# A change to a kernel

A Trainium2 kernel in raw Bass. Each change is traced through the code before it is run; then its result is given, and at the end why.

## The inputs

From the reference program:

~~~python
D_MODEL = 1024
BATCH = 1
SEQ = 256
DEPTH = 1
GRID_W = 64
CTX_LEN = 256
N_HEADS = 8
N_KV_HEADS = 2
HEAD_DIM = 128
ROPE_THETA = 10000.0
Q_BLOCK = 128
CONV_DIM = 512
CONV_WIDTH = 31
FFN_DIM = 2816
FFN_CONV_WIDTH = 3
EPS = 1e-6
Q_DIM = N_HEADS * HEAD_DIM
KV_DIM = N_KV_HEADS * HEAD_DIM
IN_DIM = Q_DIM + 2 * KV_DIM + 2 * CONV_DIM + 2 * D_MODEL
SPLITS = (Q_DIM, Q_DIM + KV_DIM, Q_DIM + 2 * KV_DIM, Q_DIM + 2 * KV_DIM + 2 * CONV_DIM)
CHUNK = 64
HEAD_DIM_2 = 64
H_SB = 8
H_CH = 8
W_SB = H_SB * HEAD_DIM_2
W_CH = H_CH * HEAD_DIM_2
MIX_WIDTH = W_SB + W_CH
LOOKBACK = 8
BAND = (LOOKBACK + 1) * CHUNK
REL_CLIP = 128
D_FF = 2816
PLE_DIM = 256
NEG_INF = -1e30
_drawn_inputs = setup_inputs
def setup_inputs(seed=0):
    out = dict(first_inputs(seed))
    for name, value in second_inputs(seed + 1).items():
        if name != "x":
            out[name + "_2"] = value
    return out
def setup_inputs(seed=0):
    import zlib
    import numpy as np
    out = dict(_drawn_inputs(seed))
    spreads = {}
    factors = {'ctx': 3.254,
     'norm1_g': 8.0,
     'q_norm_g': 8.0,
     'k_norm_g': 8.0,
     'conv_dw_b': 6.132,
     'conv_ln_g': 23.648,
     'conv_ln_b': 23.872,
     'norm2_g': 6.739,
     'ffn_dw_b': 8.0,
     'rel_bias_2': 7.431,
     'g_ffn2_pre_2': 2.803,
     'g_ffn2_post_2': 4.09,
     'g_ple_post_2': 3.073}
    for name, (base, spread) in spreads.items():
        noise = np.random.default_rng([zlib.crc32(name.encode()), seed]).standard_normal(out[name].shape)
        drawn = base * np.exp(spread * noise) if base else spread * noise
        out[name] = __import__('jax').numpy.asarray(drawn.astype(out[name].dtype))
    for name, factor in factors.items():
        out[name] = (out[name] * factor).astype(out[name].dtype)
    return out
~~~

## The kernel

This version passes the check below. Parts that the changes do not touch are left out, as marked.

~~~python
from contextlib import ExitStack
import numpy as np
import concourse.bass as bass
from concourse import mybir
P = 128
D = 1024
KD = D // P
T = 256
TT = T // P
HD = 128
NH = 8
NKV = 2
CD = 512
# ... lines 14 to 18 left out
F = 2816
KF = F // P
NPAIR = KF // 2
H2 = 8
HD2 = 64
W2 = H2 * HD2
EPS = 1e-6
CH = 2048
NR = 4
SC = 3 * P
GH = 4
# ... lines 30 to 38 left out
_n = 0
for _name, _rows in VROWS:
# ... lines 41 to 52 stand in the diff
        STAGES.append((f"pv{_h - 1}", 0, 1))
    _turn = []
    for _ in range(MOD_PER_HEAD[_h]):
        _block, _k = MOD_BLOCKS[1 + len(MOD_AT) // KD], len(MOD_AT) % KD
# ... lines 57 to 65 left out
STAGES += [("qa", 2, 2), ("ka", 2, 2), ("va", 2, 2), ("qb", 2, 2), ("stick0", 0, 1), ("kb", 2, 2),
# ... lines 67 to 74 stand in the diff
for _name, _nc, _na in STAGES:
    SPLIT[_name], ACC[_name] = _s, len(BANK)
# ... lines 77 to 83 left out
    for _ in range(_na):
        BANK.append(_free)
# ... lines 86 to 92 stand in the diff
USED = []
_u = 0
# ... lines 95 to 101 stand in the diff
            _u += 1
            USED.append(("chunk_used", _u))
        elif _name in TOKEN_STAGES:
# ... lines 105 to 111 left out
FREED = {}
def _freed(stage, sem, first):
# ... lines 114 to 121 stand in the diff
    FREED[ACC["u"] + _j] = ("conv_in", _j // 2 + 1)
# ... lines 123 to 126 left out
for _j in range(4):
# ... lines 128 to 131 left out
for _n in range(3):
    for _j in range(22):
        FREED[ACC[f"up{_n}"] + _j] = ("h_full", NPAIR * _n + _j // 2 + 1)
for _n, _name in enumerate(("down1", "wout2", "down2")):
    _freed(_name, "f_y", 4 * _n + 1)
for _n, _name in enumerate(("qa", "ka", "qb", "kb")):
# ... lines 138 to 140 left out
for _n in range(2):
    _freed(f"stick{_n}", "stick_o", _n + 1)
    _freed(f"band{_n}", "band_o", _n + 1)
# ... lines 144 to 151 stand in the diff
sc_ready nm_ready p_exp p_rec p_scaled pt_ps pt_done a_hi a_lo g_raw g_sig yb_done ya_done mg_full mg_hi mg_lo
# ... lines 153 to 157 left out
def build(nc, a):
    ctx = ExitStack()
    with ctx:
        def sb(name, shape, dt=F32, where=ctx):
            return where.enter_context(nc.sbuf_tensor(name, shape, dt))
        raw = [sb(f"raw{i}", [P, CH]) for i in range(NR)]
        whi = [sb(f"whi{i}", [P, CH], F32R) for i in range(NR)]
        wlo = [sb(f"wlo{i}", [P, CH], F32R) for i in range(NR)]
        X = sb("X", [P, TT, D])
        XN = sb("XN", [P, TT, D])
        FULL = sb("FULL", [P, KD, T])
        xhi = sb("x_hi", [P, KD, T], F32R)
        xlo = sb("x_lo", [P, KD, T], F32R)
        consts = sb("consts", [P, C_END])
        vt = sb("vt", [P, 3, P])
        sct = sb("sct", [P, KD, 32])
        modv = sb("modv", [P, 16, 2])
        mod2 = sb("mod2", [P, 32])
        gainA = sb("gainA", [P, 3, KD])
        small = sb("small", [P, 160])
        ss, ri = small[:, 0:2], small[:, 2:4]
        fss, fri = small[:, 4:6], small[:, 6:8]
        qss, qri = small[:, 8:40], small[:, 40:72]
# ... lines 181 to 183 left out
        minus_half = small[:, 136:137]
# ... lines 185 to 198 stand in the diff
        ph1.close()
# ... lines 200 to 207 left out
        qk2t = [sb(f"qk2_{n}", [P, H2 // 2, T], F32, ph3) for n in ("qa", "ka", "qb", "kb")]
# ... lines 209 to 211 left out
        ph3.close()
# ... lines 213 to 224 stand in the diff
        def accb(i):
            return acc[:, BANK[i], :]
        def half(buf, t):
            flat = buf[:, :, :].rearrange("p a b -> p (a b)")
# ... lines 229 to 276 stand in the diff
                kind.append(("mod_used", mods))
# ... lines 278 to 284 left out
        block = ctx.enter_context(nc.Block())
        @block.sync
        def _(sp):
            def slot_free(c):
# ... lines 289 to 311 stand in the diff
                    pair_load(q // 2, q)
                with sp.Fori(1, 5) as m:
                    for q in range(4):
                        sp.wait_ge(s["lo_done"], SPLIT[name] + 4 * m + q - NR + 1)
# ... lines 316 to 320 left out
        def _(pool):
            n_chain = [0]
            def chain(ins):
                n_chain[0] += 1
                ins.then_inc(s["pool_chain"], 1)
                pool.wait_ge(s["pool_chain"], n_chain[0])
# ... lines 327 to 330 left out
            chain(pool.memset(conv_x[:, :, T + PAD:T + 2 * PAD], 0.0))
# ... lines 332 to 338 stand in the diff
                for t in range(TT):
                    pool.tensor_tensor(rope[:, w, t * HD:(t + 1) * HD], g_,
                                       consts[:, C_COS + t * HD:C_COS + (t + 1) * HD], ALU.mult)
                    chain(pool.tensor_tensor(
                        rope[:, w + 1, t * HD:(t + 1) * HD].rearrange("p (i two) -> p i two", two=2), gsw,
                        consts[:, C_SIN + t * HD:C_SIN + (t + 1) * HD].rearrange("p (i two) -> p i two", two=2),
                        ALU.mult))
# ... lines 346 to 368 stand in the diff
                return v.rearrange("p (k n) -> p k n", n=1).broadcast_to([P, v.shape[1], T])
# ... lines 370 to 446 left out
        def _(pe):
            def chunk_ready(n):
                pe.wait_ge(s["lo_done"], n + 1)
# ... lines 450 to 454 left out
            def product(out, xh, xl, wh, wl, x_stationary, start, stop):
                if x_stationary:
                    pe.matmul(out, xh, wh, start=start, stop=False)
                    pe.matmul(out, xh, wl, start=False, stop=False)
                    return pe.matmul(out, xl, wh, start=False, stop=stop)
                pe.matmul(out, wh, xh, start=start, stop=False)
                pe.matmul(out, wh, xl, start=False, stop=False)
                return pe.matmul(out, wl, xh, start=False, stop=stop)
# ... lines 463 to 472 left out
            def tiles_stage(si, i, xh=xhi, xl=xlo, kt=KD, banks=1, n=None):
                chunk_ready(si)
                for b in range(banks):
# ... lines 476 to 482 stand in the diff
                        k_ready(c)
                def multiply(c, x, order):
                    w = [r[(si0 + c) % NR][:, :].rearrange("p (k n) -> p k n", k=kt) for r in (whi, wlo)]
                    xh, xl, t = stats[x]
                    for k, b in order:
# ... lines 488 to 490 left out
                        mm = product(accb(i0 + x * nb + b), xh[:, kk, t * P:(t + 1) * P],
                                     xl[:, kk, t * P:(t + 1) * P], w[0][:, k, b * 512:(b + 1) * 512],
                                     w[1][:, k, b * 512:(b + 1) * 512], True, kk == 0, kk == total - 1)
# ... lines 494 to 499 stand in the diff
                    ready(c)
                    for x in range(len(stats)):
                        mm = multiply(c, x, by_row)
# ... lines 503 to 508 stand in the diff
                    if x == 0:
                        ready(chunks - 1)
                    multiply(chunks - 1, x, by_bank)
            def mod_chunk(block, k, c):
                i = MOD_ACC[block]
                pe.wait_ge(landed[c % NR], 16 * (c // NR + 1))
                if k == 0:
                    bank_free(i)
                for b in range(MB):
                    mm = pe.matmul(acc[32 * b:32 * b + 32, MOD_BANK, :], sct[:, k, :],
# ... lines 519 to 525 stand in the diff
                mm.then_inc(s["mod_ps"], 1)
            def transpose_tokens(n, source, ready="xn_ready", first=None, tiles=range(KD)):
                for t in range(TT):
                    pe.wait_ge(s[ready], (TT * n if first is None else first) + t + 1)
                    for k in tiles:
                        mm = pe.transpose(tp[:, k // 2, (k % 2) * T + t * P:(k % 2) * T + (t + 1) * P],
                                          source[:, t, k * P:(k + 1) * P], ident)
# ... lines 533 to 547 stand in the diff
                if u >= 4:
                    pe.wait_ge(s["q_t"], u - 3)
# ... lines 550 to 565 stand in the diff
            for j in range(2, 4):
                rope_transposes(4 + j)
            def scores(h):
                for t in range(TT):
                    if h == 0:
                        pe.wait_ge(s["q_t"], 8)
# ... lines 572 to 639 left out
                tiles_stage(SPLIT["convout"] + j, ACC["convout"] + 2 * j, cvt_hi, cvt_lo, KC, 2)
# ... lines 641 to 645 left out
            token_stage(SPLIT["wout"], ACC["wout"], 4, 2, 2, x_tiles, KD,
                        lambda c: pe.wait_ge(s["mg_lo"], c + 1))
# ... lines 648 to 729 left out
            token_stage(SPLIT["va"], ACC["va"], 2, 4, 1, x_tiles, KD)
# ... lines 731 to 738 left out
            token_stage(SPLIT["vb"], ACC["vb"], 2, 4, 1, x_tiles, KD)
# ... lines 740 to 785 left out
            token_stage(SPLIT["wout2"], ACC["wout2"], 4, 2, 2, x_tiles, KD, mixer_ready)
# ... lines 787 to 801 left out
            token_stage(SPLIT["gate"], ACC["gate"], 4, 2, 2, x_tiles, KD, lambda c: x_ready(7, c))
        @block.scalar
        def _(act):
# ... lines 805 to 811 left out
            def splits_to(n):
                while n_split[0] < min(n, N_SPLIT):
                    si = n_split[0]
                    c = chunk_of[si]
                    split(si % NR, c % NR, 16 * (c // NR + 1), USED[si - NR] if si >= NR else None)
                    n_split[0] += 1
            def bank_ready(i):
                act.wait_ge(s["acc_ready"], i + 1)
            def x_hi(n, gain, shift, dst, banks=range(4)):
                for b in banks:
                    act.wait_ge(s["xt_ps"], 4 * n + b + 1)
                    if gain is None:
                        ins = act.copy(dst[:, 2 * b:2 * b + 2, :], tp[:, b, :].rearrange("p (k n) -> p k n", k=2))
                    else:
                        for k in (2 * b, 2 * b + 1):
# ... lines 827 to 860 stand in the diff
                    act.wait_ge(s["q_ss"], u)
                if v_tile is not None:
                    act.copy(V[:, v_tile, :], accb(i)[:, NKV * HD:2 * NKV * HD]).then_inc(s["v_done"], 1)
                for h in range(heads):
                    ins = act.activation(half(XN, 3)[:, h * HD:(h + 1) * HD], accb(i)[:, h * HD:(h + 1) * HD],
                                         ACT.Square, accum_out=qss[:, 4 * u + h:4 * u + h + 1])
                ins.then_inc(s["q_ss"], 1)
            def unit_out(u):
                act.wait_ge(s["q_tps"], u + 1)
                if u < 4:
                    b, t = u // 2, u % 2
                    dst = QT[:, 4 * b:4 * b + 4, t * P:(t + 1) * P]
                    ps = tp[:, u % 4, :].rearrange("p (h n) -> p h n", h=4)
                else:
                    t = (u - 4 + 2) % 4
# ... lines 876 to 893 stand in the diff
# ... lines 894 to 897 left out
            def pv_hi(h):
                bank_ready(ACC[f"pv{h}"])
                act.copy(side_hi[:, h, :], accb(ACC[f"pv{h}"])[:, 0:T]).then_inc(s["a_hi"], 1)
# ... lines 901 to 1103 left out
        def _(dve):
            n_split, n_chain, n_shift = [0], [0], [0]
            def chain(ins):
                n_chain[0] += 1
                ins.then_inc(s["dve_chain"], 1)
                dve.wait_ge(s["dve_chain"], n_chain[0])
# ... lines 1110 to 1114 left out
            def splits_to(n):
                while n_split[0] < min(n, N_SPLIT):
                    si = n_split[0]
                    split(si % NR, chunk_of[si] % NR, si + 1)
                    n_split[0] += 1
# ... lines 1120 to 1124 left out
            def scale_tokens(n, t, source):
                dve.wait_ge(s["ri_ready"], TT * n + t + 1)
                dve.tensor_scalar(XN[:, t, :], source[:, t, :], ri[:, t:t + 1], None, ALU.mult)\
                    .then_inc(s["xn_ready"], 1)
            def norm_tile(n, t, sem, value):
                dve.wait_ge(s[sem], value)
                mean_square(t, X, ss, "ss_ready")
# ... lines 1132 to 1138 stand in the diff
                        continue
                    dst = dl if shift is None else FULL
                    for k in (2 * b, 2 * b + 1):
                        ins = dve.scalar_tensor_tensor(dst[:, k, :], tp[:, b, (k % 2) * T:(k % 2 + 1) * T],
                                                       gain[:, k:k + 1], dh[:, k, :], ALU.mult, ALU.subtract)
                    if shift is not None:
                        ins.then_inc(s["shift_dve"], 1)
                        dve.wait_ge(s["shift_dve"], n_shift[0] + 1)
                        n_shift[0] += 1
                        for k in (2 * b, 2 * b + 1):
                            ins = dve.tensor_scalar(dl[:, k, :], FULL[:, k, :], shift(k), None, ALU.add)
                    ins.then_inc(s["xlo"], 1)
            dve.memset(sct[:, :, :], 0.0).then_inc(s["sct_zero"], 1)
            def mod_row(block):
                bank_ready(MOD_ACC[block])
# ... lines 1154 to 1182 stand in the diff
                def by_head(v):
# ... lines 1184 to 1188 left out
                dve.wait_ge(s["q_ri"], u + 1)
# ... lines 1190 to 1201 left out
                for h in range(heads):
                    ins = dve.tensor_tensor(
                        t2[:, h * HD:(h + 1) * HD].rearrange("p (i two) -> p i two", two=2),
                        qn[:, h * HD:(h + 1) * HD].rearrange("p (i two) -> p i two", two=2)[:, :, ::-1],
                        rope[:, kind_ + 1, t * HD:(t + 1) * HD].rearrange("p (i two) -> p i two", two=2), ALU.mult)
# ... lines 1207 to 1216 stand in the diff
                                  accb(ACC["u"] + 2 * j).rearrange("p (q n) -> p q n", q=2),
# ... lines 1218 to 1223 stand in the diff
            splits_to(SPLIT["g2"] + 2)
# ... lines 1225 to 1306 left out
            for j in range(4):
# ... lines 1308 to 1314 left out
                    .then_inc(s["mg_full"], 1)
# ... lines 1316 to 1322 stand in the diff
                for b in range(2):
                    i = ACC[name] + 2 * t + b
                    bank_ready(i)
                    dve.tensor_tensor(XN[:, t, b * 512:(b + 1) * 512], accb(i), bc[:, gate, b * 512:(b + 1) * 512],
                                      ALU.mult).then_inc(s["res_y"], 1)
                dve.wait_ge(s["res_y"], first + 2 * t + 2)
                dve.tensor_tensor(X[:, t, :], X[:, t, :], XN[:, t, :], ALU.add).then_inc(s[sem], 1)
# ... lines 1330 to 1523 left out
def constants():
# ... lines 1525 to 1539 left out
        k[:, C_SIN + t * HD:C_SIN + (t + 1) * HD] = sin
# ... lines 1541 to 1546 stand in the diff
            np.asarray(inputs["conv_dw_w"]).reshape(TAPS * KC, P),
# ... lines 1548 to 1550 left out
    for r, rows in enumerate(tall):
        out[:, r, 0:len(rows)] = rows.T
    return out
SHAPES = {"x": (T, D), "ctx": (T, D), "c": (D,), "c_ctx": (D,), "w_mod": (D, 6 * D), "b_mod": (6 * D,),
# ... lines 1555 to 1563 left out
def kernel(**inputs):
# ... lines 1565 to 1567 left out
    arrays = {name: np.ascontiguousarray(inputs[name]).reshape(shape) for name, shape in SHAPES.items()}
# ... lines 1569 to 1574 stand in the diff
    aps = {name: nc.dram_tensor(f"in_{name}", v.shape, mybir.dt.from_np(v.dtype), kind="ExternalInput").ap()
# ... lines 1576 to 1580 left out
~~~

## The check

Each version is built for the chip and then run in the instruction-level simulator with its race detector on. The run must end, and the outputs must be finite and agree with the reference within bounds. A version can fail by a data race, a semaphore race, a deadlock, NaN or inf, wrong values, a read of memory that it has not written, or a refusal by the build. The simulator fills memory that was never written with NaN and refuses most reads of bytes that still belong to an earlier tile. The race detector takes semaphore waits and drains, with what follows from them, as order. Queue order serves between TensorE's matmuls and transposes, except in the row-tile case below; on another engine it does not order a compute instruction's write after an earlier compute instruction's read, whatever the distance. It also counts as data races, when nothing orders them, two engines on one PSUM bank and 32-partition quadrant, reads included; two matmuls from different row tiles of one tiling mode into one bank and quadrant; and two Pool instructions in which different Q7 cores both read or both write the same 16 partitions, the cores being counted from each operand's start partition. A wait on an engine's compute instruction covers its earlier compute instructions. Most reads of SBUF or PSUM bytes last written under another tensor's name are refused, padding included.

## Change 1, to the kernel above

~~~diff
--- before.py
+++ after.py
@@ -41,12 +41,12 @@
     VAT[_name] = _n
     _n += _rows
 assert _n <= P
-C_ID, C_TRI, C_NEG, C_AVG, C_COS, C_SIN, C_SEL, C_END = 0, 128, 256, 384, 512, 768, 1024, 1032
+C_ID, C_SEL, C_SUM, C_FIRST, C_TRI, C_NEG, C_AVG, C_COS, C_SIN, C_END = 0, 128, 136, 138, 138, 266, 394, 522, 778, 1034
 MOD_BLOCKS = ("modA", "modB", "modC")
 MB, MW = 4, 512
 MOD_BANK = 3
 MOD_PER_HEAD = (1, 1, 2, 2, 2, 2, 3, 3)
-STAGES = [("modA", KD, 1), ("q", 4, 4), ("u", 4, 4), ("kv", 2, 4), ("g0", 1, 1), ("g1", 1, 1)]
+STAGES = [("q", 4, 4), ("u", 4, 4), ("kv", 2, 4), ("g0", 1, 1), ("g1", 1, 1)]
 MOD_AT = []
 for _h in range(NH):
     if _h:
@@ -67,8 +67,6 @@
            ("vb", 2, 2), ("stick1", 0, 1), ("band0", 0, 1), ("band1", 0, 1), ("wout2", 4, 4),
            ("up2", 22, 22), ("proj", 1, 0), ("down2", 11, 4), ("gate", 4, 4)]
 STREAM = [(_name, _j) for _name, _nc, _ in STAGES for _j in range(_nc)]
-STREAM.remove(("q", 0))
-STREAM.insert(STREAM.index(("modA", KD - 1)), ("q", 0))
 POS = {_chunk: _c for _c, _chunk in enumerate(STREAM)}
 SPLIT, ACC, BANK = {}, {}, []
 _s = _free = 0
@@ -86,7 +84,8 @@
         _free = (_free + 1) % _banks
 N_SPLIT = _s
 MOD_DONE = {_block: max(_h for _h, _b, _ in MOD_AT if _b == _block) for _block in MOD_BLOCKS[1:]}
-MOD_ACC = {"modA": ACC["modA"], "modB": ACC[f"modB.{KD - 1}"], "modC": ACC[f"modC.{KD - 1}"]}
+MOD_N = {"modB": KD + 1, "modC": KD + 2}
+MOD_ACC = {"modB": ACC[f"modB.{KD - 1}"], "modC": ACC[f"modC.{KD - 1}"]}
 def before_in_bank(i):
     return next((n for n in range(i - 1, -1, -1) if BANK[n] == BANK[i]), None)
 TOKEN_STAGES = ("q", "kv", "wout", "down0", "down1", "va", "vb", "wout2", "down2", "gate")
@@ -95,7 +94,7 @@
 for _name, _nc, _na in STAGES:
     if _name.startswith("mod"):
         continue
-    _runs = 2 if _name == "q" else 1
+    _runs = 1
     for _j in range(_nc):
         _per = _nc // _runs
         if _name == "proj":
@@ -114,8 +113,8 @@
     n = {st[0]: st[2] for st in STAGES}[stage]
     for j in range(n):
         FREED[ACC[stage] + j] = (sem, first + j)
-for _j, _name in enumerate(MOD_BLOCKS):
-    FREED[MOD_ACC[_name]] = ("mod_out", _j + 1)
+for _name in MOD_BLOCKS[1:]:
+    FREED[MOD_ACC[_name]] = ("mod_out", MOD_N[_name])
 _freed("q", "q_norm", 1)
 _freed("kv", "q_norm", 5)
 for _j in range(4):
@@ -144,8 +143,41 @@
 _freed("gate", "gate_s", 1)
 for _name in ("wout", "down0", "down1", "wout2", "down2", "gate"):
     assert BANK[ACC[_name]] % 2 == 0, _name
-SEMS = """hi_done lo_done mod_used mod_row mod_ps chunk_used acc_ready const_in vec_in x_in ctx_in p_in gain_in table_in
-sct_zero silu_c mod_out affine1 affine1c tables
+U0, G0 = NH * HD + 2 * NKV * HD, NH * HD + 2 * NKV * HD + 2 * CD
+def square(w, c0):
+    return (w, 0, 8, c0, 256)
+def deep(w, r, c0):
+    return (w, r, 4, c0, 512)
+def wide(w, r):
+    return (w, r, 2, 0, D)
+SOURCE = {"q": [wide("w_in", 2 * r) for r in range(4)],
+          "kv": [deep("w_in", 4 * r, NH * HD) for r in range(2)],
+          "u": [square("w_in", U0 + CD * h + 256 * j) for j in range(2) for h in range(2)],
+          "convout": [deep("w_conv_out", 0, 512 * j) for j in range(2)],
+          "wout": [wide("w_out", 2 * r) for r in range(4)],
+          "qa": [square("w_in_2", 256 * j) for j in range(2)],
+          "ka": [square("w_in_2", W2 + 256 * j) for j in range(2)],
+          "va": [deep("w_in_2", 4 * r, 2 * W2) for r in range(2)],
+          "qb": [square("w_in_2", 3 * W2 + 256 * j) for j in range(2)],
+          "kb": [square("w_in_2", 4 * W2 + 256 * j) for j in range(2)],
+          "vb": [deep("w_in_2", 4 * r, 5 * W2) for r in range(2)],
+          "wout2": [wide("w_out_2", 2 * r) for r in range(4)],
+          "proj": [wide("w_ple_proj_2", 0)],
+          "gate": [wide("w_ple_gate_2", 2 * r) for r in range(4)]}
+for _j in range(NH):
+    SOURCE[f"g{_j}"] = [square("w_in", G0 + 256 * _j)]
+for _b, _name in enumerate(MOD_BLOCKS[1:]):
+    for _k in range(KD):
+        SOURCE[f"{_name}.{_k}"] = [("w_mod", _k, 1, (_b + 1) * MB * MW, MB * MW)]
+for _j in range(4):
+    SOURCE[f"attnout{_j}"] = [square("w_attn_out", 256 * _j)]
+for _n, (_gate, _up) in enumerate(((("w_up", 0), ("w_up", F)), (("w_ffn1_gate_2", 0), ("w_ffn1_up_2", 0)),
+                                   (("w_ffn2_gate_2", 0), ("w_ffn2_up_2", 0)))):
+    SOURCE[f"up{_n}"] = [square(w, c0 + 256 * _j) for _j in range(NPAIR) for w, c0 in (_gate, _up)]
+for _n, _name in enumerate(("w_down", "w_ffn1_down_2", "w_ffn2_down_2")):
+    SOURCE[f"down{_n}"] = [wide(_name, 2 * r) for r in range(11)]
+SEMS = """hi_done lo_done mod_used mod_row mod_ps chunk_used acc_ready const_in rest_in vec_in x_in ctx_in p_in gain_in table_in
+sct_zero silu_c moda_ps xt_in x0_hi x0_lo mod_out affine1 tables
 ss_ready ri_ready xn_ready xt_ps shift_dve xhi xlo
 q_ss v_done q_ri q_norm q_rot q_tps q_t
 glu_sig conv_in conv_out conv_dve ln_mean ln_c ln_sq ln_var ln_ve ln_r ln_diag ln_bc ln_n ln_y ln_hi ln_lo
@@ -185,14 +217,17 @@
         fss2 = small[:, 140:144]
         lnv = small[:, 138:140]
         modrow = sb("modrow", [P, MW])
+        ph0 = ExitStack()
+        early = [sb(f"early{i}", [P, CH], F32, ph0) for i in range(4)]
+        ph0.close()
         ph1 = ExitStack()
         QT = sb("QT", [P, NH, T], F32, ph1)
         KT = sb("KT", [P, NKV, 2 * T], F32, ph1)
         V = sb("V", [P, 4, NKV * HD], F32, ph1)
+        side_hi = sb("side_hi", [P, KD, T], F32R, ph1)
+        side_lo = sb("side_lo", [P, KD, T], F32R, ph1)
         G = sb("G", [P, 16, T], F32, ph1)
         conv_x = sb("conv_x", [P, KC, T + 2 * PAD], F32, ph1)
-        side_hi = sb("side_hi", [P, KD, T], F32R, ph1)
-        side_lo = sb("side_lo", [P, KD, T], F32R, ph1)
         cvt_hi = sb("cvt_hi", [P, KC, T], F32R, ph1)
         cvt_lo = sb("cvt_lo", [P, KC, T], F32R, ph1)
         rope = G[:, 8:13, :]
@@ -213,12 +248,15 @@
         acc = ctx.enter_context(nc.psum_tensor("acc", [P, NR, 512], F32))
         tp = ctx.enter_context(nc.psum_tensor("tp", [P, 4, 512], F32))
         s = {n: ctx.enter_context(nc.semaphore(n)) for n in SEMS}
+        early_in = [ctx.enter_context(nc.semaphore(f"early_in{i}")) for i in range(4)]
         landed = [ctx.enter_context(nc.semaphore(f"landed{i}")) for i in range(NR)]
         ident = consts[:, C_ID:C_ID + P]
         negtri = consts[:, C_TRI:C_TRI + P]
         negone = consts[:, C_NEG:C_NEG + P]
         avg = consts[:, C_AVG:C_AVG + P]
         pick = consts[:, C_SEL:C_SEL + 2 * MB]
+        pick_sum = consts[:, C_SUM:C_SUM + 2]
+        CTX = G[:, 0:8, :].rearrange("p (t k) n -> p t (k n)", t=TT)
         def vec(name, n, off=0):
             at = VAT[name] + off
             return vt[:, 0, at:at + n]
@@ -229,48 +267,12 @@
             return flat[:, t * 512:(t + 1) * 512]
         full2 = FULL[:, :, :].rearrange("p a b -> p (a b)")
         xn2 = XN[:, :, :].rearrange("p a b -> p (a b)")
-        def cols(w, k, c0, n):
-            return w[0:k * P, c0:c0 + n].rearrange("(k p) n -> p k n", p=P)
-        def rows(w, r, k):
-            return w[r * P:(r + k) * P, :].rearrange("(k p) n -> p k n", p=P)
-        def deep(w, r, c0):
-            return w[r * P:(r + 4) * P, c0:c0 + 512].rearrange("(k p) n -> p k n", p=P)
-        w_in, w_in2, w_mod = a["w_in"], a["w_in_2"], a["w_mod"]
-        QKV = NH * HD
-        U0, G0 = QKV + 2 * NKV * HD, QKV + 2 * NKV * HD + 2 * CD
-        src = {"modA": [w_mod[k * P:(k + 1) * P, 0:MB * MW].rearrange("(a p) n -> p a n", a=1) for k in range(KD)],
-               "q": [deep(w_in, 4 * r, 512 * b) for b in range(2) for r in range(2)],
-               "kv": [deep(w_in, 4 * r, QKV) for r in range(2)],
-               "u": [cols(w_in, 8, U0 + CD * h + 256 * j, 256) for j in range(2) for h in range(2)],
-               "convout": [cols(a["w_conv_out"], 4, 512 * j, 512) for j in range(2)],
-               "wout": [rows(a["w_out"], 2 * r, 2) for r in range(4)],
-               "qa": [cols(w_in2, 8, 256 * j, 256) for j in range(2)],
-               "ka": [cols(w_in2, 8, W2 + 256 * j, 256) for j in range(2)],
-               "va": [deep(w_in2, 4 * r, 2 * W2) for r in range(2)],
-               "qb": [cols(w_in2, 8, 3 * W2 + 256 * j, 256) for j in range(2)],
-               "kb": [cols(w_in2, 8, 4 * W2 + 256 * j, 256) for j in range(2)],
-               "vb": [deep(w_in2, 4 * r, 5 * W2) for r in range(2)],
-               "wout2": [rows(a["w_out_2"], 2 * r, 2) for r in range(4)],
-               "proj": [rows(a["w_ple_proj_2"], 0, 2)],
-               "gate": [rows(a["w_ple_gate_2"], 2 * r, 2) for r in range(4)]}
-        for j in range(NH):
-            src[f"g{j}"] = [cols(w_in, 8, G0 + 256 * j, 256)]
-        for b, block in enumerate(MOD_BLOCKS[1:]):
-            for k in range(KD):
-                first = (b + 1) * MB * MW
-                src[f"{block}.{k}"] = [w_mod[k * P:(k + 1) * P, first:first + MB * MW].rearrange("(a p) n -> p a n", a=1)]
-        for j in range(4):
-            src[f"attnout{j}"] = [cols(a["w_attn_out"], 8, 256 * j, 256)]
-        glu = [((a["w_up"], 0), (a["w_up"], F)), ((a["w_ffn1_gate_2"], 0), (a["w_ffn1_up_2"], 0)),
-               ((a["w_ffn2_gate_2"], 0), (a["w_ffn2_up_2"], 0))]
-        down = [a["w_down"], a["w_ffn1_down_2"], a["w_ffn2_down_2"]]
-        for n in range(3):
-            src[f"down{n}"] = [rows(down[n], 2 * r, min(2, KF - 2 * r)) for r in range(11)]
+        stream = a["stream"]
         kind = []
         mods = 0
         for name, j in STREAM:
             block, _, k = name.partition(".")
-            if block in MOD_BLOCKS and (int(k) if k else j) == KD - 1:
+            if block in MOD_BLOCKS and int(k) == KD - 1:
                 kind.append(("acc_ready", MOD_ACC[block] + 1))
             elif block in MOD_BLOCKS:
                 mods += 1
@@ -289,23 +291,42 @@
                 if c >= NR:
                     sem, value = kind[c - NR]
                     sp.wait_ge(s[sem], value)
+            def ring(c):
+                slot_free(c)
+                sp.dma_start(raw[c % NR][:, :], stream[c, :, :]).then_inc(landed[c % NR], 16)
+            def first_block(k):
+                if k >= 4:
+                    sp.wait_ge(s["moda_ps"], k - 3)
+                sp.dma_start(early[k % 4][:, :], a["early"][k, :, :]).then_inc(early_in[k % 4], 16)
             sp.dma_start(vt[:, :, :], a["vecs"]).then_inc(s["vec_in"], 16)
-            for name, j in STREAM:
+            for t in range(TT):
+                sp.dma_start(X[:, t, :], a["x"][t * P:(t + 1) * P, :]).then_inc(s["x_in"], 16)
+            first_block(0)
+            ring(POS["q", 0])
+            first_block(1)
+            first_block(2)
+            ring(POS["q", 1])
+            first_block(3)
+            first_block(4)
+            ring(POS["q", 2])
+            first_block(5)
+            first_block(6)
+            ring(POS["q", 3])
+            first_block(7)
+            ring(POS["u", 0])
+            sp.dma_start(consts[:, C_FIRST:C_END], a["consts"][:, C_FIRST:C_END]).then_inc(s["rest_in"], 16)
+            ring(POS["u", 1])
+            sp.dma_start(CTX, a["ctx"].rearrange("(t p) d -> p t d", p=P)).then_inc(s["ctx_in"], 16)
+            for name, j in STREAM[POS["u", 2]:]:
                 c0 = POS[name, 0]
                 if not name.startswith("up"):
-                    c = POS[name, j]
-                    slot_free(c)
-                    w = src[name][j]
-                    sp.dma_start(raw[c % NR][:, :].rearrange("p (k n) -> p k n", k=w.shape[1]), w)\
-                        .then_inc(landed[c % NR], 16)
+                    ring(POS[name, j])
                     continue
                 if j:
                     continue
-                halves = glu[int(name[2:])]
                 def pair_load(j, q):
-                    w, first = halves[q % 2]
-                    sp.dma_start(raw[(c0 + q) % NR][:, :].rearrange("p (k n) -> p k n", k=8),
-                                 w[:, bass.ds(first + 256 * j, 256)].rearrange("(k p) n -> p k n", p=P))\
+                    sp.dma_start(raw[(c0 + q) % NR][:, :].rearrange("p (a n) -> p a n", a=1),
+                                 stream[bass.ds(c0 + 2 * j + q % 2, 1), :, :].rearrange("a p n -> p a n"))\
                         .then_inc(landed[(c0 + q) % NR], 16)
                 for q in range(4):
                     slot_free(c0 + q)
@@ -332,7 +353,21 @@
             pool.dma_start(rope[:, 4, 0:HD], bcast(a["k_norm_g"], HD)).then_inc(s["gain_in"], 16)
             pool.dma_start(rope[:, 4, HD:2 * HD], bcast(a["q_norm_g"], HD)).then_inc(s["gain_in"], 16)
             pool.wait_ge(s["gain_in"], 32)
-            pool.wait_ge(s["const_in"], 16)
+            def power(out, sem):
+                pool.tensor_tensor(out, out, minus_half.broadcast_to([P, out.shape[1]]), ALU.pow).then_inc(sem, 1)
+            def rsqrt(out, in_, width, sem):
+                chain(pool.tensor_scalar(out, in_, 1.0 / width, EPS, ALU.mult, ALU.add))
+                power(out, sem)
+            def rsqrt_norm(n):
+                for t in range(TT):
+                    pool.wait_ge(s["ss_ready"], TT * n + t + 1)
+                    rsqrt(ri[:, t:t + 1], ss[:, t:t + 1], 1, s["ri_ready"])
+            def rsqrt_unit(u):
+                pool.wait_ge(s["q_ss"], u + 1)
+                heads = 4 if u < 4 else NKV
+                rsqrt(qri[:, 4 * u:4 * u + heads], qss[:, 4 * u:4 * u + heads], HD, s["q_ri"])
+            rsqrt_norm(0)
+            pool.wait_ge(s["rest_in"], 16)
             for w, gat, factor in ((0, HD, float(HD) ** -0.5), (2, 0, 1.0)):
                 g_ = rope[:, 4, gat:gat + HD]
                 gsw = g_.rearrange("p (i two) -> p i two", two=2)[:, :, ::-1]
@@ -346,23 +381,15 @@
                 if factor != 1.0:
                     pool.tensor_scalar(rope[:, w:w + 2, :], rope[:, w:w + 2, :], factor, None, ALU.mult)\
                         .then_inc(s["tables"], 1)
-            def power(out, sem):
-                pool.tensor_tensor(out, out, minus_half.broadcast_to([P, out.shape[1]]), ALU.pow).then_inc(sem, 1)
-            def rsqrt(out, in_, width, sem):
-                chain(pool.tensor_scalar(out, in_, 1.0 / width, EPS, ALU.mult, ALU.add))
-                power(out, sem)
             def norm(n, tiles=(0, 1)):
                 for t in tiles:
                     pool.wait_ge(s["ss_ready"], TT * n + t + 1)
                     pool.tensor_tensor(ri[:, t:t + 1], ss[:, t:t + 1], minus_half, ALU.pow).then_inc(s["ri_ready"], 1)
-            for n in range(2):
-                for t in range(TT):
-                    pool.wait_ge(s["ss_ready"], TT * n + t + 1)
-                    rsqrt(ri[:, t:t + 1], ss[:, t:t + 1], 1, s["ri_ready"])
-            for u in range(8):
-                pool.wait_ge(s["q_ss"], u + 1)
-                heads = 4 if u < 4 else NKV
-                rsqrt(qri[:, 4 * u:4 * u + heads], qss[:, 4 * u:4 * u + heads], HD, s["q_ri"])
+            for u in range(4):
+                rsqrt_unit(u)
+            rsqrt_norm(1)
+            for u in range(4, 8):
+                rsqrt_unit(u)
             pool.wait_ge(s["conv_in"], 2)
             conv = XN[:, 1, :].rearrange("p (k n) -> p k n", k=KC)
             def per_channel(v):
@@ -476,7 +503,7 @@
                     bank_free(i + b)
                     mm = feature_tiles(si, i + b, xh, xl, kt, b, n)
                     mm.then_inc(s["acc_ready"], 1)
-            def token_stage(si0, i0, chunks, kt, nb, stats, total, k_ready=None):
+            def token_stage(si0, i0, chunks, kt, nb, stats, total, k_ready=None, x_wait=None):
                 def ready(c):
                     chunk_ready(si0 + c)
                     if k_ready is not None:
@@ -494,6 +521,9 @@
                         if kk == total - 1:
                             mm.then_inc(s["acc_ready"], 1)
                     return mm
+                def tile_ready(x):
+                    if x_wait is not None:
+                        x_wait(x)
                 by_row = [(k, b) for k in range(kt) for b in range(nb)]
                 by_bank = [(k, b) for b in range(nb) for k in range(kt)]
                 for c in range(chunks - 2):
@@ -503,6 +533,7 @@
                     mm.then_inc(s["chunk_used"], 1)
                 ready(chunks - 2)
                 for x in range(len(stats)):
+                    tile_ready(x)
                     mm = multiply(chunks - 2, x, by_row)
                     if x == len(stats) - 1:
                         mm.then_inc(s["chunk_used"], 1)
@@ -519,7 +550,7 @@
                                    raw[c % NR][:, b * MW:(b + 1) * MW], start=(k == 0), stop=(k == KD - 1))
                 mm.then_inc(s["mod_used" if k < KD - 1 else "acc_ready"], 1)
             def mod_turn(block):
-                pe.wait_ge(s["mod_row"], MOD_BLOCKS.index(block) + 1)
+                pe.wait_ge(s["mod_row"], MOD_N[block])
                 for q in range(4):
                     mm = pe.matmul(acc[:, MOD_BANK, 2 * MB * q:2 * MB * (q + 1)], modrow[:, q * P:(q + 1) * P], pick,
                                    start=True, stop=True)
@@ -533,15 +564,75 @@
                         if t == TT - 1 and k % 2:
                             mm.then_inc(s["xt_ps"], 1)
             def x_ready(n, b):
-                pe.wait_ge(s["xlo"], 4 * n + b + 1)
+                pe.wait_ge(s["xlo"], 4 * (n - 1) + b + 1)
             x_tiles = [(xhi, xlo, 0), (xhi, xlo, 1)]
+            def first_mod(k):
+                pe.wait_ge(early_in[k % 4], 16 * (k // 4 + 1))
+                if k >= 2:
+                    pe.wait_ge(s["mod_row"], k - 1)
+                for j in range(2):
+                    for b in range(MB):
+                        r = MB * j + b
+                        mm = pe.matmul(tp[32 * b:32 * b + 32, k % 2, 0:T], sct[:, r, :],
+                                       early[k % 4][:, r * T:(r + 1) * T], start=(j == 0), stop=(j == 1))
+                mm.then_inc(s["moda_ps"], 1)
+            def first_turn(k):
+                pe.wait_ge(s["mod_row"], k + 1)
+                for q in range(2):
+                    mm = pe.matmul(tp[:, 2, 4 * k + 2 * q:4 * k + 2 * q + 2],
+                                   modrow[:, (k % 2) * T + q * P:(k % 2) * T + (q + 1) * P], pick_sum,
+                                   start=True, stop=True)
+                mm.then_inc(s["mod_ps"], 1)
+            def x_transposes():
+                for t in range(TT):
+                    pe.wait_ge(s["xn_ready"], t + 1)
+                    for k in range(KD):
+                        mm = pe.transpose(acc[:, k // 2, (k % 2) * T + t * P:(k % 2) * T + (t + 1) * P],
+                                          XN[:, t, k * P:(k + 1) * P], ident)
+                        if t == TT - 1 and k % 2:
+                            mm.then_inc(s["xt_ps"], 1)
+            def q_tile(k):
+                chunk_ready(SPLIT["q"] + k // 2)
+                pe.wait_ge(s["x0_lo"], k + 1)
+                if k == 0:
+                    pe.wait_ge(s["xt_in"], 4)
+                w = [r[(SPLIT["q"] + k // 2) % NR][:, :].rearrange("p (k n) -> p k n", k=2) for r in (whi, wlo)]
+                for b in range(2):
+                    for t in range(TT):
+                        mm = product(accb(ACC["q"] + 2 * b + t), xhi[:, k, t * P:(t + 1) * P],
+                                     xlo[:, k, t * P:(t + 1) * P], w[0][:, k % 2, b * 512:(b + 1) * 512],
+                                     w[1][:, k % 2, b * 512:(b + 1) * 512], True, k == 0, k == KD - 1)
+                        if k == KD - 1:
+                            mm.then_inc(s["acc_ready"], 1)
+                if k % 2 and k < KD - 1:
+                    mm.then_inc(s["chunk_used"], 1)
             pe.wait_ge(s["const_in"], 16)
             pe.wait_ge(s["silu_c"], 1)
-            for k in range(KD):
-                if k == 4:
-                    transpose_tokens(0, XN)
-                mod_chunk("modA", k, POS["modA", k])
-            mod_turn("modA")
+            first_mod(0)
+            x_transposes()
+            first_turn(0)
+            first_mod(1)
+            first_turn(1)
+            q_tile(0)
+            first_mod(2)
+            q_tile(1)
+            first_turn(2)
+            first_mod(3)
+            first_turn(3)
+            first_mod(4)
+            q_tile(2)
+            first_turn(4)
+            q_tile(3)
+            first_mod(5)
+            first_turn(5)
+            first_mod(6)
+            q_tile(4)
+            first_turn(6)
+            first_mod(7)
+            q_tile(5)
+            first_turn(7)
+            q_tile(6)
+            q_tile(7)
             def rope_transposes(u):
                 heads = 4 if u < 4 else 2
                 pe.wait_ge(s["q_rot"], u + 1)
@@ -550,16 +641,14 @@
                 for h in range(heads):
                     mm = pe.transpose(tp[:, u % 4, h * P:(h + 1) * P], half(FULL, 2 * (u % 2))[:, h * P:(h + 1) * P], ident)
                 mm.then_inc(s["q_tps"], 1)
-            for b in range(2):
-                token_stage(SPLIT["q"] + 2 * b, ACC["q"] + 2 * b, 2, 4, 1, x_tiles, KD,
-                            (lambda c: (x_ready(0, 2 * c), x_ready(0, 2 * c + 1))) if b == 0 else None)
-                if b == 0:
-                    transpose_tokens(1, XN)
+            pe.wait_ge(s["rest_in"], 16)
             for j in range(4):
                 rope_transposes(j)
                 tiles_stage(SPLIT["u"] + j, ACC["u"] + j)
-            x_ready(1, 3)
-            token_stage(SPLIT["kv"], ACC["kv"], 2, 4, 1, x_tiles + [(side_hi, side_lo, 0), (side_hi, side_lo, 1)], KD)
+            pe.wait_ge(s["q_t"], 4)
+            transpose_tokens(1, CTX)
+            token_stage(SPLIT["kv"], ACC["kv"], 2, 4, 1, x_tiles + [(side_hi, side_lo, 0), (side_hi, side_lo, 1)], KD,
+                        x_wait=lambda x: x_ready(1, 3) if x == 2 else None)
             for j in range(2):
                 tiles_stage(SPLIT[f"g{j}"], ACC[f"g{j}"])
                 rope_transposes(4 + j)
@@ -827,34 +916,46 @@
                             ins = act.activation(dst[:, k, :], tp[:, b, (k % 2) * T:(k % 2 + 1) * T], ACT.Identity,
                                                  scale=gain[:, k:k + 1], bias=0.0 if shift is None else shift(k))
                     ins.then_inc(s["xhi"], 1)
-            act.dma_start(consts[:, :], a["consts"]).then_inc(s["const_in"], 16)
-            act.dma_start(X[:, :, :], a["x"].rearrange("(t p) d -> p t d", p=P)).then_inc(s["x_in"], 16)
-            CTX = G[:, 0:8, :].rearrange("p (t k) n -> p t (k n)", t=TT)
+            act.dma_start(consts[:, 0:C_FIRST], a["consts"][:, 0:C_FIRST]).then_inc(s["const_in"], 16)
             act.wait_ge(s["vec_in"], 16)
             act.wait_ge(s["sct_zero"], 1)
             act.activation(sct[:, :, 0], vec("c", 8), ACT.Silu)
             act.activation(sct[:, :, 1], vec("c_ctx", 8), ACT.Silu).then_inc(s["silu_c"], 1)
-            def norm(n, source):
-                for t in range(TT):
-                    act.activation(XN[:, t, :], source[:, t, :], ACT.Square, scale=float(D) ** -0.5,
+            for t in range(TT):
+                act.wait_ge(s["x_in"], 16 * (t + 1))
+                act.activation(XN[:, t, :], X[:, t, :], ACT.Square, scale=float(D) ** -0.5,
+                               accum_out=ss[:, t:t + 1]).then_inc(s["ss_ready"], 1)
+            for t in range(TT):
+                act.wait_ge(s["ri_ready"], t + 1)
+                act.activation(XN[:, t, :], X[:, t, :], ACT.Identity, scale=ri[:, t:t + 1]).then_inc(s["xn_ready"], 1)
+            def first_hi(k):
+                act.wait_ge(s["affine1"], k + 1)
+                act.activation(xhi[:, k, :], FULL[:, k, :], ACT.Identity, scale=gainA[:, 0, k:k + 1],
+                               bias=modv[:, k, 0:1]).then_inc(s["x0_hi"], 1)
+            act.wait_ge(s["xt_in"], 4)
+            first_hi(0)
+            splits_to(1)
+            first_hi(1)
+            first_hi(2)
+            splits_to(2)
+            first_hi(3)
+            first_hi(4)
+            splits_to(3)
+            first_hi(5)
+            first_hi(6)
+            splits_to(4)
+            first_hi(7)
+            splits_to(SPLIT["u"] + 1)
+            def context_norm():
+                act.wait_ge(s["ctx_in"], 16)
+                junk = cvt_hi[:, :, :].rearrange("p a b -> p (a b)")
+                for t in range(TT):
+                    act.activation(junk, CTX[:, t, :], ACT.Square, scale=float(D) ** -0.5,
                                    accum_out=ss[:, t:t + 1]).then_inc(s["ss_ready"], 1)
                 for t in range(TT):
-                    act.wait_ge(s["ri_ready"], TT * n + t + 1)
-                    act.activation(XN[:, t, :], source[:, t, :], ACT.Identity, scale=ri[:, t:t + 1])\
+                    act.wait_ge(s["ri_ready"], TT + t + 1)
+                    act.activation(CTX[:, t, :], CTX[:, t, :], ACT.Identity, scale=ri[:, t:t + 1])\
                         .then_inc(s["xn_ready"], 1)
-            act.wait_ge(s["x_in"], 16)
-            norm(0, X)
-            splits_to(1)
-            act.dma_start(CTX, a["ctx"].rearrange("(t p) d -> p t d", p=P)).then_inc(s["ctx_in"], 16)
-            act.wait_ge(s["affine1"], 1)
-            x_hi(0, gainA[:, 0, :], lambda k: modv[:, k, 0:1], xhi)
-            splits_to(2)
-            act.wait_ge(s["ctx_in"], 16)
-            act.wait_ge(s["xt_ps"], 4)
-            norm(1, CTX)
-            splits_to(4)
-            act.wait_ge(s["affine1c"], 1)
-            x_hi(1, gainA[:, 1, :], lambda k: modv[:, k, 1:2], side_hi)
             def unit_squares(u, i, heads, v_tile):
                 bank_ready(i)
                 if u:
@@ -876,18 +977,22 @@
                     dst = KT[:, :, t * P:(t + 1) * P]
                     ps = tp[:, u % 4, 0:NKV * P].rearrange("p (h n) -> p h n", h=NKV)
                 act.copy(dst, ps).then_inc(s["q_t"], 1)
-            splits_to(SPLIT["q"] + 4)
-            act.wait_ge(s["xt_ps"], 8)
             for u in range(4):
                 unit_squares(u, ACC["q"] + u, 4, None)
-                splits_to(SPLIT["u"] + u + 1)
+                splits_to(SPLIT["u"] + min(u + 2, 4))
             for j in range(2):
                 unit_out(2 * j)
                 unit_out(2 * j + 1)
+                if j == 1:
+                    splits_to(SPLIT["kv"] + 2)
                 bank_ready(ACC["u"] + 2 * j + 1)
                 act.activation(half(XN, j), accb(ACC["u"] + 2 * j + 1), ACT.Sigmoid)\
                     .then_inc(s["glu_sig"], 1)
-                splits_to(SPLIT["kv"] + j + 1)
+                if j == 0:
+                    splits_to(SPLIT["kv"] + 1)
+                    context_norm()
+            splits_to(SPLIT["g0"] + 1)
+            x_hi(1, gainA[:, 1, :], lambda k: modv[:, k, 1:2], side_hi)
             splits_to(SPLIT["g0"] + 2)
             for u in range(4, 8):
                 unit_squares(u, ACC["kv"] + u - 4, NKV, (u - 4 + 2) % 4)
@@ -1132,7 +1237,7 @@
                 scale_tokens(n, t, X)
             def x_lo(n, gain, shift, dh, dl, banks=range(4)):
                 for b in banks:
-                    dve.wait_ge(s["xhi"], 4 * n + b + 1)
+                    dve.wait_ge(s["xhi"], 4 * (n - 1) + b + 1)
                     if gain is None:
                         dve.tensor_tensor(dl[:, 2 * b:2 * b + 2, :], tp[:, b, :].rearrange("p (k n) -> p k n", k=2),
                                           dh[:, 2 * b:2 * b + 2, :], ALU.subtract).then_inc(s["xlo"], 1)
@@ -1154,29 +1259,68 @@
                 dve.tensor_copy(modrow[:, :], accb(MOD_ACC[block])).then_inc(s["mod_row"], 1)
             def mod_out(block):
                 n = MOD_BLOCKS.index(block)
-                dve.wait_ge(s["mod_ps"], n + 1)
+                dve.wait_ge(s["mod_ps"], MOD_N[block])
                 ps = acc[:, MOD_BANK, 0:8 * MB].rearrange("p (q b c) -> p b q c", q=4, b=MB)
                 bias = vec("b_mod", 16, 16 * n)
-                if n == 0:
-                    ins = dve.tensor_tensor(modv[:, :, :].rearrange("p (b q) c -> p b q c", b=MB),
-                                            bias.rearrange("p (b q c) -> p b q c", b=MB, c=1).broadcast_to([P, MB, 4, 2]),
-                                            ps, ALU.add)
-                else:
-                    ins = dve.tensor_tensor(mod2[:, 16 * (n - 1):16 * n].rearrange("p (b q) -> p b q", b=MB),
-                                            bias.rearrange("p (b q) -> p b q", b=MB), ps[:, :, :, 0], ALU.add)
-                ins.then_inc(s["mod_out"], 1)
-            mod_row("modA")
+                dve.tensor_tensor(mod2[:, 16 * (n - 1):16 * n].rearrange("p (b q) -> p b q", b=MB),
+                                  bias.rearrange("p (b q) -> p b q", b=MB), ps[:, :, :, 0], ALU.add)\
+                    .then_inc(s["mod_out"], 1)
+            def first_row(k):
+                dve.wait_ge(s["moda_ps"], k + 1)
+                dve.tensor_copy(modrow[:, (k % 2) * T:(k % 2 + 1) * T], tp[:, k % 2, 0:T]).then_inc(s["mod_row"], 1)
+            def first_out(k):
+                dve.wait_ge(s["mod_ps"], k + 1)
+                by_part = modv[:, :, :].rearrange("p (q k) c -> p q k c", q=2)
+                bias = vec("b_mod", 16).rearrange("p (q k c) -> p q k c", q=2, c=1)
+                dve.tensor_tensor(by_part[:, :, k, :], bias[:, :, k, :].broadcast_to([P, 2, 2]),
+                                  tp[:, 2, 4 * k:4 * k + 4].rearrange("p (q c) -> p q c", q=2), ALU.add)\
+                    .then_inc(s["mod_out"], 1)
+                dve.wait_ge(s["mod_out"], k + 1)
+                dve.scalar_tensor_tensor(gainA[:, 0:2, k], modv[:, 8 + k, :], 1.0,
+                                         vec("norm1_g", 1, k).broadcast_to([P, 2]), ALU.add, ALU.mult)\
+                    .then_inc(s["affine1"], 1)
+            def first_lo(k):
+                dve.wait_ge(s["x0_hi"], k + 1)
+                dve.wait_ge(s["affine1"], k + 1)
+                dve.scalar_tensor_tensor(FULL[:, k, :], FULL[:, k, :], gainA[:, 0, k:k + 1], xhi[:, k, :], ALU.mult,
+                                         ALU.subtract).then_inc(s["shift_dve"], 1)
+                n_shift[0] += 1
+                dve.wait_ge(s["shift_dve"], n_shift[0])
+                dve.tensor_scalar(xlo[:, k, :], FULL[:, k, :], modv[:, k, 0:1], None, ALU.add).then_inc(s["x0_lo"], 1)
+            first_row(0)
+            for b in range(4):
+                dve.wait_ge(s["xt_ps"], b + 1)
+                dve.tensor_copy(half(FULL, b), acc[:, b, :]).then_inc(s["xt_in"], 1)
             dve.wait_ge(s["vec_in"], 16)
-            mod_out("modA")
-            dve.wait_ge(s["mod_out"], 1)
-            for w, sem in ((0, "affine1"), (1, "affine1c")):
-                dve.scalar_tensor_tensor(gainA[:, w, :], modv[:, 8:16, w], 1.0, vec("norm1_g", 8), ALU.add, ALU.mult)\
-                    .then_inc(s[sem], 1)
-            dve.wait_ge(s["affine1"], 1)
+            dve.wait_ge(s["xt_in"], 4)
+            first_out(0)
+            first_lo(0)
             splits_to(1)
-            x_lo(0, gainA[:, 0, :], lambda k: modv[:, k, 0:1], xhi, xlo)
+            first_row(1)
+            first_out(1)
+            first_lo(1)
+            first_row(2)
+            first_out(2)
+            first_lo(2)
+            splits_to(2)
+            first_row(3)
+            first_out(3)
+            first_lo(3)
+            first_row(4)
+            first_out(4)
+            first_lo(4)
+            splits_to(3)
+            first_row(5)
+            first_out(5)
+            first_lo(5)
+            first_row(6)
+            first_out(6)
+            first_lo(6)
+            first_row(7)
             splits_to(4)
-            x_lo(1, gainA[:, 1, :], lambda k: modv[:, k, 1:2], side_hi, side_lo)
+            first_out(7)
+            first_lo(7)
+            splits_to(SPLIT["u"] + 1)
             def unit(u, i, heads, t, kind_):
                 w = heads * HD
                 qn, t1, t2 = (half(FULL, x)[:, 0:w] for x in (1, 2 * (u % 2), 3))
@@ -1207,10 +1351,9 @@
                 chain(ins)
                 dve.tensor_tensor(t1, t1, t2, ALU.add).then_inc(s["q_rot"], 1)
             dve.wait_ge(s["tables"], 1)
-            splits_to(SPLIT["q"] + 4)
             for u in range(4):
                 unit(u, ACC["q"] + u, 4, u % 2, 0)
-                splits_to(SPLIT["u"] + u + 1)
+                splits_to(SPLIT["u"] + min(u + 2, 4))
             for j in range(2):
                 dve.wait_ge(s["glu_sig"], j + 1)
                 dve.tensor_tensor(conv_x[:, 2 * j:2 * j + 2, PAD:PAD + T],
@@ -1218,6 +1361,8 @@
                                   half(XN, j).rearrange("p (q n) -> p q n", q=2), ALU.mult)\
                     .then_inc(s["conv_in"], 1)
                 splits_to(SPLIT["kv"] + j + 1)
+            splits_to(SPLIT["g0"] + 1)
+            x_lo(1, gainA[:, 1, :], lambda k: modv[:, k, 1:2], side_hi, side_lo)
             splits_to(SPLIT["g0"] + 2)
             for u in range(4, 8):
                 unit(u, ACC["kv"] + u - 4, NKV, u % 2, 2 if u < 6 else None)
@@ -1316,7 +1461,7 @@
                 dve.wait_ge(s["mg_hi"], j + 1)
                 dve.tensor_tensor(xlo[:, 2 * j:2 * j + 2, :], FULL[:, 2 * j:2 * j + 2, :], xhi[:, 2 * j:2 * j + 2, :],
                                   ALU.subtract).then_inc(s["mg_lo"], 1)
-            dve.wait_ge(s["mod_out"], 3)
+            dve.wait_ge(s["mod_out"], MOD_N["modC"])
             chain(dve.scalar_tensor_tensor(gainA[:, 2, :], mod2[:, 16:24], 1.0, vec("norm2_g", 8), ALU.add, ALU.mult))
             splits_to(SPLIT["wout"] + 4)
             def residual(name, t, gate, first, sem):
@@ -1541,6 +1686,7 @@
     for b in range(MB):
         for c in range(2):
             k[32 * b + c, C_SEL + 2 * b + c] = 1.0
+            k[32 * b + c, C_SUM + c] = 1.0
     return k
 def vectors(inputs):
     tall = [np.concatenate([np.asarray(inputs[name]).reshape(-1, P) for name, _ in VROWS]),
@@ -1569,6 +1715,15 @@
     rel = np.ascontiguousarray(inputs["rel_bias_2"])[0]
     arrays["bias"] = np.pad(rel[:, 1:], ((0, 0), (0, 2 * T - 2 * P + P - 1)), mode="edge")
     arrays["consts"] = constants()
+    stream = np.empty((len(STREAM), P, CH), np.float32)
+    for c, (name, j) in enumerate(STREAM):
+        w, r, k, c0, n = SOURCE[name][j]
+        stream[c] = arrays[w][r * P:(r + k) * P, c0:c0 + n].reshape(k, P, n).transpose(1, 0, 2).reshape(P, CH)
+    first = arrays["w_mod"][:, 0:2 * D].reshape(KD, P, 2, KD, P).transpose(3, 1, 0, 2, 4)
+    arrays["early"] = np.ascontiguousarray(first).reshape(KD, P, CH)
+    for w in sorted({SOURCE[name][j][0] for name, j in STREAM}):
+        del arrays[w]
+    arrays["stream"] = stream
     arrays["vecs"] = vectors(arrays)
     for name in [n for n, _ in VROWS] + ["conv_dw_w", "ffn_dw_w", "ffn_dw_b"]:
         del arrays[name]
~~~

### Trace

1. The hunks, in order.
- Constants: `C_SUM`, `C_FIRST` are new and the columns are reordered. `modA` leaves `STAGES`, `MOD_N` gives 9 and 10, and `q` has one run.
- `SOURCE` and the host array `stream` replace `src`. `a["early"]` holds the first 2048 modulation columns.
- SBUF: `early` is four [P, 2048] tensors in a scope closed before `ph1`; `side_hi` and `side_lo` move ahead of `G`.
- SP: `ring`, `first_block`, per-tile X loads, split constants, and the `CTX` load.
- Pool: `rsqrt_norm(0)` comes before the tables, and norm 1 comes after unit 3.
- PE: `first_mod`, `first_turn`, `x_transposes`, `q_tile`, and a late `transpose_tokens(1, CTX)`.
- ACT: `first_hi`, and `context_norm` with `junk` in `cvt_hi`.
- DVE: `first_row`, `first_out`, `first_lo`; `xhi` and `xlo` counts drop by four.
- Host: packing and `C_SUM`.

2. Do the early buffers overlap anything live? They take 4 x 8192 = 32768 bytes per partition. QT 8192, KT 4096, V 4096, side_hi 8192 and side_lo 8192 also total 32768, so `G` (rope) and `conv_x` lie beyond. QT is first written after `q_tps`, which PE raises after all `first_mod` reads. V and side_hi come later still. No overlap in time.

3. Is the early layout right? The transpose (3,1,0,2,4) gives [k][p][r][q][n], so `early[k % 4][:, r*T:(r+1)*T]` is K-tile r with shift and scale columns of block k. `first_mod` puts r = b and r = 4+b into quadrant b, with start on j = 0. The clear covers a bank and quadrant, so the four groups do not disturb each other. `pick_sum` has ones at rows 32b+c, adding the quadrants. `sct` is zeroed, so all 128 rows of `modrow` are written. The result lands at 4k+2q+c, and `first_out` reads it as (q c). Values agree.

4. PSUM banks of `tp`. `first_mod(k)` uses bank k%2 and waits `mod_row` >= k-1, so row k-2 has been copied. `first_turn(k+1)` writes bank 2 after `mod_row` >= k+2. DVE issues that row copy after `first_out(k)`, and a wait covers earlier DVE instructions. `modrow` half k%2 is rewritten after `mod_ps` >= k-1. Rope unit 2 reuses bank 2 behind `q_rot` >= 3, past `first_out(7)`. All are ordered.

5. x transposes use acc banks 0..3. DVE copies bank b after `xt_ps` >= b+1, and `q_tile(0)` waits `xt_in` >= 4 before accumulating. `q_tile` finishes (b,t) as 00, 01, 10, 11, matching accumulators 0..3 and units u = 2b+t. `chunk_used` rises at k = 1, 3, 5.

6. Deadlock? Start: PE `first_turn(1)` needs row 1, which follows DVE `first_lo(0)` and `splits_to(1)`; ACT gives `first_hi(0)` and split 0, both available. Middle: `q_tile(2)` needs `x0_lo` 3 and chunk 1; DVE reaches them before waiting on `first_out(4)`, whose turn 4 follows `q_tile(2)`. `first_row(4)` needs only `first_mod(4)`, issued before it. End: `first_turn(7)` needs row 7, after `first_lo(6)`, which needs turn 6, already issued. SP's `first_block(7)` waits `moda_ps` >= 4, below what mod 7 needs. No cycle.

7. Later counts. `mod_row`, `mod_ps` and `mod_out` reach 8 in the first phase, so 9 and 10 for modB and modC fit. `x_ready(1, 3)` waits `xlo` >= 4, and context produces exactly four. `xt_ps` 5..8 and `xn_ready` 3, 4 follow from 4 and 2. Left-out waits on these semaphores cannot be checked.

8. FULL in `first_lo(k)`: DVE overwrites after `x0_hi` >= k+1, which closes the ACT read. It waits `shift_dve` before reading back. gainA and modv are guarded by `mod_out` and `affine1`.

9. Constants: columns 0..137 suffice for `ident`, `pick` and `pick_sum`. Pool and PE each wait `rest_in` before the others.

10. ss and ri reuse. ACT rewrites `ss` after its earlier wait `ri_ready` >= 2. Pool rewrites `ri[:, t]` after `ss_ready` >= 3, and ACT issued that behind its reads of `ri`. Closed.

11. `context_norm` itself. For t = 0 and 1 it runs `act.activation(junk, CTX[:, t, :], ACT.Square, ...)` with the same `junk`, all 1024 elements of `cvt_hi`. What orders the second write after the first? The first raises `ss_ready`, but ACT waits on nothing between them; its `ri_ready` waits are in the following loop. The old norm wrote `XN[:, t, :]`, a different place for each t. In `unit_squares`, where the same scratch `half(XN, 3)` is rewritten, ACT first waits on its own `q_ss` >= u. The detector takes waits and drains as order, with queue order serving only TensorE. The Trainium skill's "ScalarE: Activation LUTs" says back-to-back ACTIVATEs overlap by about 93 ns, so issue order by itself does not show that the first has finished when the second starts. These are two unordered writes to the same bytes. The values are never read, so only the race check would object.

12. Is the in-place `CTX` write safe? It follows `ri_ready` >= 3, derived from the Square's `ss_ready`. PE transposes wait on `xn_ready`. PE reuses all four `tp` banks after `q_t` >= 4. Closed.

13. kv: `tile_ready(2)` falls in the first of two chunks, before any side operand is read. The streamed `up` pairs index c0 + 2j + q%2, matching the gate/up order in `SOURCE`. The down stages give 11 x 2 = 22 rows of tiles.

14. Weighing. Arithmetic, counts and slot reuse hold where printed. The one open place is the pair of ACT writes to `junk`, unordered on every schedule. The doubt is whether the detector orders two writes of one ACT queue, since its stated exception names a write after a read. The forecast is a data race on `cvt_hi`, with a pass as the close alternative.

Verdict before the run: it fails with a data race (chance of passing: 48 in 100).

### Result

The version failed with a semaphore race.

~~~text
SemaphoreRace: Activation (I-5955) waits for semaphore $110 x_in >= 16, which can be met by SP (I-53) (incremented it to 16) and also by SP (I-54) (incremented it to 32): on hardware the wait may pass after either.
~~~

## Trying a fix

The message concerns Activation's wait for `x_in` >= 16, the first pass of `act.wait_ge(s["x_in"], 16 * (t + 1))`. SP's new loop issues two X loads, I-53 and I-54, and both add 16 to `x_in`. SP waits on nothing between them, and Activation's wait orders neither load. Each load's sixteen increments come from engines that finish independently, so some from tile 1 can complete the count of 16 before tile 0 has landed. The split of the single X load set this off. The Trainium skill's "DMA: Bandwidth & Descriptors" asks for one semaphore per load in flight. Each tile therefore needs its own semaphore, awaited at 16. Waiting for 32 would be sound but would undo the per-tile start. The early blocks already use a semaphore per slot, and `gain_in` is awaited only at its full 32.

~~~diff
--- before.py
+++ after.py
@@ -177,5 +177,5 @@
 for _n, _name in enumerate(("w_down", "w_ffn1_down_2", "w_ffn2_down_2")):
     SOURCE[f"down{_n}"] = [wide(_name, 2 * r) for r in range(11)]
-SEMS = """hi_done lo_done mod_used mod_row mod_ps chunk_used acc_ready const_in rest_in vec_in x_in ctx_in p_in gain_in table_in
+SEMS = """hi_done lo_done mod_used mod_row mod_ps chunk_used acc_ready const_in rest_in vec_in x_in x_in1 ctx_in p_in gain_in table_in
 sct_zero silu_c moda_ps xt_in x0_hi x0_lo mod_out affine1 tables
 ss_ready ri_ready xn_ready xt_ps shift_dve xhi xlo
@@ -301,5 +301,5 @@
             sp.dma_start(vt[:, :, :], a["vecs"]).then_inc(s["vec_in"], 16)
             for t in range(TT):
-                sp.dma_start(X[:, t, :], a["x"][t * P:(t + 1) * P, :]).then_inc(s["x_in"], 16)
+                sp.dma_start(X[:, t, :], a["x"][t * P:(t + 1) * P, :]).then_inc(s[("x_in", "x_in1")[t]], 16)
             first_block(0)
             ring(POS["q", 0])
@@ -923,5 +923,5 @@
             act.activation(sct[:, :, 1], vec("c_ctx", 8), ACT.Silu).then_inc(s["silu_c"], 1)
             for t in range(TT):
-                act.wait_ge(s["x_in"], 16 * (t + 1))
+                act.wait_ge(s[("x_in", "x_in1")[t]], 16)
                 act.activation(XN[:, t, :], X[:, t, :], ACT.Square, scale=float(D) ** -0.5,
                                accum_out=ss[:, t:t + 1]).then_inc(s["ss_ready"], 1)
~~~

Each X load now has a semaphore that no other printed instruction raises, so 16 means that exactly that tile has landed. One semaphore is added; the printed names leave the total likely within what a kernel can allocate. A left-out wait on `x_in` would now cover tile 0 alone. The larger risk is a hidden second fault: the two `junk` writes of step 11 have no wait between them. A pass is somewhat more likely than not. Chance of passing: 58 in 100.

The patched version failed with a data race.

~~~text
RaceCondition: Single-core race (core 0)
WRITE(cvt_hi) without proper synchronization with prior op WRITE(cvt_hi) which is Activation instruction #44, but this WRITE is only synchronized with Activation instructions through #34.
Prior Instruction I-6032 : ACT Activation wait:S[ctx_in]>=16 out=[dt.float32r@cvt_hi_set:[[1024, 128], [1, 1024]], dt.float32@small_set:[[160, 128], [1, 1]]] in=[dt.float32@G_set:[[4096, 128], [1, 1024]], 0, 0.03125, 0] func=ActivationFunctionType.Square  update:S[ss_ready]++1
Current Instruction I-6033 : ACT Activation out=[dt.float32r@cvt_hi_set:[[1024, 128], [1, 1024]], dt.float32@small_set+1:[[160, 128], [1, 1]]] in=[dt.float32@G_set+1024:[[4096, 128], [1, 1024]], 0, 0.03125, 0] func=ActivationFunctionType.Square  update:S[ss_ready]++1
~~~

### A second try, on top of the first

The first fault is gone: the run passed the X loads and stopped at a second fault that the first one hid, the one step 11 names. I-6032 and I-6033 are the two `ACT.Square` activations of `context_norm`. Each writes all 1024 elements of `cvt_hi` through `junk`, and Activation is synchronized only through #34 while the first write is #44. The change replaced the per-tile `XN[:, t, :]` destination with one scratch. The repair tried here makes the second write wait for the first. `ss_ready` stands at 2 after norm 0 and the first context Square raises it to 3, so waiting for `TT + t` before each Square asks for 2, then 3. In `unit_squares` the shared `half(XN, 3)` already has such a wait on `q_ss`, and norm 0 still writes separate tiles.

~~~diff
--- before.py
+++ after.py
@@ -951,4 +951,5 @@
                 junk = cvt_hi[:, :, :].rearrange("p a b -> p (a b)")
                 for t in range(TT):
+                    act.wait_ge(s["ss_ready"], TT + t)
                     act.activation(junk, CTX[:, t, :], ACT.Square, scale=float(D) ** -0.5,
                                    accum_out=ss[:, t:t + 1]).then_inc(s["ss_ready"], 1)
~~~

At t = 1 the wait for 3 is met only by the first context Square, which Activation issued just before. At t = 0 the wait for 2 is already met by norm 0, so neither can deadlock. Later writes to `cvt_hi` follow Activation's waits on `ri_ready`, which cover the second Square. What remains is a third hidden fault in the reordered context path or in left-out counts; the printed lines show none, so a pass is more likely. Chance of passing: 75 in 100.

The patched version passed the check.

The run confirms that separate semaphores for the X tiles and the `ss_ready` wait together satisfy the check; the patched version was not run on a chip. The first patch cures the partial count and keeps the per-tile start. The second orders the two Squares that share `junk`. Only scratch that is never read depended on that order, so this wait serves the check and changes no result. The printed lines show no further place to mend.

## Why change 1 failed

The rule for the X loads comes from the Trainium skill, "DMA: Bandwidth & Descriptors": only the full total of the DMAs in flight on a semaphore says that their data has landed. The old code had one DMA of X, so its 16 was the full total. The page reports stale partitions on trn2 from such a shared count, so the Square could read stale rows of `X[:, 0, :]` and a result on the chip could be wrong.

The second rule is the detector's. Two writes of the same bytes on ACT need a wait or a drain between them, since queue order serves TensorE only. Before the change the two Squares wrote different tiles of `XN`. The `junk` values are never read, as step 11 says, so their order changes no result.

The trace in hindsight. No step visited the X loads. Step 1 lists "per-tile X loads" and no later step quotes the two `x_in` lines; step 10 starts at `ss`, after the data is assumed to be in. The diff shows one DMA becoming two while the wait takes the values 16, which is only part of the total, and 32. Comparing with `early_in`, one semaphore per buffer, in the same hunks would have shown the difference.

Step 11 was right about `junk`: once the X loads were mended, the next run stopped on exactly that pair. That run also settles the doubt of step 14: the detector does not order two writes of one ACT queue. Step 14 was wrong to say that the counts hold where printed, since the `x_in` count does not, and to call `junk` the one open place. The chance of 48 in 100 was too high for a fault that step 11 had already derived from the stated rule.

To carry over. When one DMA is split into several on the same semaphore, check every wait for less than their total. If a DMA that the wait does not count is ordered neither after the wait nor after the increments that it counts, the partial count does not say which has landed. A semaphore for each DMA, or a wait for the full total, mends it. When separate destinations become one scratch, check that a wait or a drain stands between its writes, unless TensorE's queue order serves.
